# A change to a kernel

A Trainium2 kernel in Tile. Each change is traced through the code before it is run; then its result is given, and at the end why.

## The inputs

From the reference program:

~~~python
D_MODEL = 1024
BATCH = 1
SEQ = 1024
DEPTH = 2
N_MEM = 256
D_MIX = D_MODEL
GROUP_WIDTH = D_MIX // 4
HEAD_DIM = 64
N_HEADS = GROUP_WIDTH // HEAD_DIM
RET_QK_DIM = HEAD_DIM // 2
RET_CHUNK = 128
RW_DECAY_LORA = 64
RW_A_LORA = 64
RW_GATE_LORA = 128
RW_DECAY_SCALE = math.exp(-0.5)
RW_GN_EPS = 64e-5
SSM_STATE = 128
SSM_GROUPS = 2
SSM_CONV = 4
SSM_CHUNK = 128
SSM_XBC = GROUP_WIDTH + 2 * SSM_GROUPS * SSM_STATE
DSA_KV_DIM = HEAD_DIM
IDX_HEADS = 4
IDX_DIM = 32
DSA_TOPK_MAX = 256
DSA_QBLOCK = 128
X_HEADS = 4
X_HEAD_DIM = D_MODEL // X_HEADS
D_FF = 2816
FFN_CONV = 3
ROPE_THETA = 10000.0
NORM_EPS = 1e-6
RET_SPLITS = (N_HEADS * RET_QK_DIM, N_HEADS * RET_QK_DIM, GROUP_WIDTH, GROUP_WIDTH)
RW_SPLITS = (GROUP_WIDTH, GROUP_WIDTH, GROUP_WIDTH, RW_DECAY_LORA, RW_A_LORA, RW_GATE_LORA)
SSM_SPLITS = (GROUP_WIDTH, SSM_XBC, N_HEADS)
DSA_SPLITS = (GROUP_WIDTH, DSA_KV_DIM, DSA_KV_DIM, IDX_HEADS * IDX_DIM, IDX_DIM, IDX_HEADS)
N_IN = sum(GROUP_COLS)
~~~

The reference program's inputs, by name, type and shape:

~~~text
x: float32 [1, 1024, 1024]
mem: float32 [1, 256, 1024]
norm_mix: float32 [2, 1024]
w_in: float32 [2, 1024, 3368]
rwkv_mu: float32 [2, 1024]
rwkv_w0: float32 [2, 256]
rwkv_w2: float32 [2, 64, 256]
rwkv_a0: float32 [2, 256]
rwkv_a2: float32 [2, 64, 256]
rwkv_g2: float32 [2, 128, 256]
rwkv_k_k: float32 [2, 256]
rwkv_k_a: float32 [2, 256]
rwkv_r_k: float32 [2, 4, 64]
rwkv_ln_w: float32 [2, 256]
rwkv_ln_b: float32 [2, 256]
ssm_conv_w: float32 [2, 4, 768]
ssm_conv_b: float32 [2, 768]
ssm_dt_bias: float32 [2, 4]
ssm_a_log: float32 [2, 4]
ssm_d: float32 [2, 4]
ssm_norm: float32 [2, 256]
idx_k_norm: float32 [2, 32]
w_out: float32 [2, 1024, 1024]
norm_cross: float32 [2, 1024]
norm_mem: float32 [2, 1024]
wq_x: float32 [2, 1024, 1024]
wk_x: float32 [2, 1024, 1024]
wv_x: float32 [2, 1024, 1024]
wo_x: float32 [2, 1024, 1024]
norm_ffn: float32 [2, 1024]
w_up: float32 [2, 1024, 5632]
ffn_conv_w: float32 [2, 3, 2816]
ffn_conv_b: float32 [2, 2816]
w_down: float32 [2, 2816, 1024]
norm_final: float32 [1024]
~~~

## The kernel

This version passes the check below. Parts that the changes do not touch are left out, as marked.

~~~python
import math
from contextlib import ExitStack, nullcontext
from itertools import chain, islice
import numpy as np
import concourse.bass as bass
import concourse.tile as tile
from concourse import mybir
F32 = mybir.dt.float32
F32R = mybir.dt.float32r
BF16 = mybir.dt.bfloat16
I32 = mybir.dt.int32
AF = mybir.ActivationFunctionType
OP = mybir.AluOpType
AX = mybir.AxisListType
PSUM = bass.MemoryType.PSUM
# ... lines 16 to 35 left out
def _cols():
    ret0, rw0, ssm0, dsa0 = 0, 768, 1792, 2820
    tiles = []
    for j in range(8):
        tiles.append(rw0 + np.arange(128) + 128 * j)
    dq = dsa0 + np.arange(256).reshape(4, 2, 32)
    tiles.append(dq[:, 0].reshape(-1))
    tiles.append(dq[:, 1].reshape(-1))
    iq = dsa0 + 384 + np.arange(128).reshape(4, 2, 16)
    tiles.append(np.concatenate([iq[:, 0].reshape(-1), iq[:, 1].reshape(-1)]))
    dk = dsa0 + 256 + np.arange(64)
    ik = dsa0 + 512 + np.arange(32)
    tiles.append(np.concatenate([dk, ik, ik[16:], ik[:16]]))
    for base in (ret0, ret0 + 128):
        r = base + np.arange(128).reshape(4, 2, 16)
        tiles.append(np.concatenate([r[:, 0].reshape(-1), r[:, 1].reshape(-1)]))
    for j in range(2):
        tiles.append(ret0 + 512 + 128 * j + np.arange(128))
    for j in range(8):
        tiles.append(ssm0 + 128 * j + np.arange(128))
    tok = np.concatenate([
# ... lines 57 to 64 left out
def _vec_layout():
    at = 0
    for name, n in [("nmix", 8), ("ncross", 8), ("nffn", 8), ("nmem", 8), ("mu", 8), ("w0", 2),
                    ("a0", 2), ("kk", 2), ("ka", 2), ("rk", 2), ("lnw", 2), ("lnb", 2), ("cw", 24),
# ... lines 69 to 74 left out
def _consts():
    c = {}
    pos = np.arange(T, dtype=np.float32)
    def angle(half):
        inv = np.float32(10000.0) ** (-np.arange(half, dtype=np.float32) / np.float32(half))
        return (pos[:, None] * inv.astype(np.float32)[None, :]).astype(np.float32).astype(np.float64)
# ... lines 81 to 106 left out
    m[:, 2:4] = np.concatenate([sc < tc, sc <= tc, sc <= tc, (sc > tc) & (sc // 16 != tc // 16)], 1).reshape(128, 2, 128)
# ... lines 108 to 121 left out
def prep(inp):
    g = {k: np.asarray(v) for k, v in inp.items()}
    out = {}
    tiles, tok = _cols()
    def slabs(w, cols):
        o = np.empty((L, len(cols), 128, KC, len(cols[0])), np.float32)
        for l in range(L):
            for j, cc in enumerate(cols):
# ... lines 130 to 144 left out
    for f in range(NF):
        ups.append(np.arange(128) + 128 * f)
        ups.append(FF + np.arange(128) + 128 * f)
# ... lines 148 to 160 left out
    put("kk", g["rwkv_k_k"], 2)
# ... lines 162 to 167 left out
    put("d", np.repeat(g["ssm_d"], 64, axis=1), 2)
    put("sn", g["ssm_norm"], 2)
    ikg = g["idx_k_norm"]
    put("ikg", np.tile(ikg, (1, 4)), 1)
    put("ikgs", np.tile(np.concatenate([ikg[:, 16:], ikg[:, :16]], 1), (1, 4)), 1)
    put("fcw", g["ffn_conv_w"].reshape(L, 3 * FF), 66)
    put("fcb", g["ffn_conv_b"], 22)
    vec[:, :, VEC["dtb"]:VEC["dtb"] + 4] = g["ssm_dt_bias"][:, None, :]
# ... lines 176 to 186 stand in the diff
    def __getitem__(self, ix):
        return self.parts[ix[1]][(ix[0],) + tuple(ix[2:])]
class K:
    def __init__(self, ctx, tc, a, out, dbg=None):
        self.tc, self.nc, self.a, self.out, self.dbg = tc, tc.nc, a, out, dbg
        pool = lambda name, bufs, **kw: ctx.enter_context(tc.tile_pool(name=name, bufs=bufs, **kw))
        self.cp = pool("cp", 1)
        self.lp = pool("lp", 1)
        self.hp = pool("hp", 8)
        self.hn = pool("hnp", 8)
        self.ap_ = pool("actp", 6)
        self.wr = pool("wr", 3)
        self.ws = pool("ws", 2)
        self.op = pool("op", 1)
        self.pa = pool("pa", 4, space=PSUM)
        self.pt = self.pa
        self.pr = pool("pr", 2, space=PSUM)
# ... lines 204 to 217 stand in the diff
        self.mm(out, wl, xh, False, stop)
    def slab(self, src, n=1024):
        with self.urgent():
            raw = self.wr.tile([128, 1024], F32, name="wraw", tag="wraw")
            with self.tc.issue_after(self.first.ins) if 0 < len(self.loads) < 4 else nullcontext():
                self.loads.append(self.nc.sync.dma_start(raw[:, :n], src))
            hi = self.ws.tile([128, 1024], F32R, name="whi", tag="whi")
            lo = self.ws.tile([128, 1024], F32R, name="wlo", tag="wlo")
            self.hilo(hi[:, :n], lo[:, :n], raw[:, :n])
        return Slab(hi, lo)
    def after(self, n):
        return self.tc.issue_after(self.loads[n].ins)
    def dram(self, name, shape, dt=F32):
        return self.dp.tile(list(shape), dt, name=name, tag=name)
    def bc(self, ap, n):
        return ap.to_broadcast([ap.shape[0], n])
    def rsq(self, pool, src, n, scale, eps, name, bufs=None):
        r = pool.tile([128, 16], F32, name=name, tag=name, **({"bufs": bufs} if bufs else {}))
        if isinstance(eps, float):
            self.nc.vector.tensor_scalar(r[:, :n], src, scale, eps, op0=OP.mult, op1=OP.add)
        else:
            self.nc.vector.scalar_tensor_tensor(r[:, :n].rearrange("p (a b) -> p a b", b=eps.shape[-1]),
                                                src.rearrange("p (a b) -> p a b", b=eps.shape[-1]), scale,
# ... lines 241 to 243 left out
    def setup(self):
# ... lines 245 to 248 left out
        for k in range(KC):
            t = self.hp.tile([128, TH], F32, name="h", tag="h")
            last = nc.sync.dma_start(t, a["xT"][k * 128:(k + 1) * 128, 0:TH])
            self.x0.append(t)
# ... lines 253 to 257 left out
    def setup2(self):
# ... lines 259 to 261 left out
        self.I = self.cm[:, 0, :]
# ... lines 263 to 265 left out
        self.mk = self.cm[:, 2:4, :].rearrange("p a b -> p (a b)")
# ... lines 267 to 269 left out
        nc.scalar.copy(self.Ur, ur[:, :128])
# ... lines 271 to 282 left out
        self.I2 = self.cp.tile([128, 64], F32, name="I2")
        for o in (0, 64):
            nc.gpsimd.tensor_copy(self.I2[o:o + 64], self.cm[o:o + 64, 0, o:o + 64])
        self.causr = self.cp.tile([128, 128], F32R, name="causr")
        nc.scalar.copy(self.causr, self.causal)
    def V(self, name, n=1, l=None, j=0):
        at = VEC[name] + j
# ... lines 290 to 292 left out
    def sq_acc(self, acc, x, k, eng=None):
# ... lines 294 to 297 left out
        else:
            s = self.op.tile([128, TH], F32, name="sq", tag="tmp", bufs=6)
            nc.scalar.activation(s[:, :n], x, AF.Square)
            (eng or (nc.vector if k == KC - 1 else nc.gpsimd)).tensor_tensor(out=acc, in0=acc, in1=s[:, :n], op=OP.add)
    def rstd(self, acc, n, nfeat, side=False):
# ... lines 303 to 308 left out
    def rstd_bc(self, r, n):
        bcp = self.pt.tile([128, 512], F32, name="rbc", tag="acc")
        for t in range(n // 128):
            self.mm(bcp[:, t * 128:(t + 1) * 128], self.bc(r[:, t:t + 1], 128), self.I)
        return bcp
    def gained(self, x, gname, l, k, dst=None):
# ... lines 315 to 317 left out
        self.nc.vector.scalar_tensor_tensor(hl[:, 1, :], x, g, hl[:, 0, :].bitcast(F32), op0=OP.mult, op1=OP.subtract)
        return hl
    def urgent(self):
        return self.tc.high_priority(offset=URGENT)
    def load_h(self, l, hf, own=None):
        src = self.a["xT"][:, hf * TH:(hf + 1) * TH] if l == 0 else self.spill[hf]
        hs = []
        for k in range(KC):
            t = (own or self.hp).tile([128, TH], F32, name="h", tag="h", bufs=KC)
            with nullcontext() if l or own else self.after(8):
                (self.nc.scalar if l else self.nc.sync).dma_start(t, src[k * 128:(k + 1) * 128, :])
            hs.append(t)
        return hs
    def proj(self, l, hf):
# ... lines 332 to 335 left out
        else:
# ... lines 337 to 339 left out
            for k in range(KC):
                hn.append(self.gained(hs[k], "nmix", l, k))
# ... lines 342 to 355 left out
        for item in order:
# ... lines 357 to 362 left out
            for j in js:
                w = self.slab(self.a["win"][l, J[name] + j])
                ps = self.pa.tile([128, TH], F32, name="pacc", tag="acc")
# ... lines 366 to 368 left out
                if name == "ds" and j <= behind:
                    late.append((ps, g[name][j]))
# ... lines 371 to 375 left out
                    with self.urgent():
                        if j == behind - 1:
                            r = self.rstd(acc, TH, D, behind > 1)
                        elif j == behind:
                            nc.scalar.copy(rb, self.rstd_bc(r, TH))
# ... lines 381 to 388 left out
    def proj_tok(self, l, hn, r, dst):
        pss = [(self.pa if t < 2 else self.pt).tile([128, 512], F32, name="ptok", tag="acc")
               for t in range(4)]
        for k0, kn in ((0, 3), (3, 3), (6, 2)):
            w = self.slab(self.a["wtok"][l, :, k0 * NTOK:(k0 + kn) * NTOK], kn * NTOK)
            for t in range(4):
                for i in range(kn):
                    k = k0 + i
                    hi, lo = hn[k][:, 0, t * 128:(t + 1) * 128], hn[k][:, 1, t * 128:(t + 1) * 128]
                    self.mm3(pss[t][:, :NTOK], hi, lo, w[:, 0, i * NTOK:(i + 1) * NTOK],
# ... lines 399 to 403 left out
    def memkv_steps(self, l):
        nc = self.nc
        n = NMEM
        ms = [self.ap_.tile([128, 4, n], F32, name="act", tag="act") for _ in range(2)]
        src = self.a["memT"].rearrange("(k p) t -> p k t", p=128)
        for i in range(2):
            with self.after(6):
                nc.sync.dma_start(ms[i], src[:, 4 * i:4 * i + 4, :])
        ms = [ms[k // 4][:, k % 4, :] for k in range(KC)]
        mn = [self.ap_.tile([128, 2, 2, n], F32R, name="act", tag="act") for _ in range(4)]
# ... lines 414 to 416 left out
        if l == 0:
# ... lines 418 to 420 left out
            self.rmem = self.lp.tile([128, 16], F32, name="rmem")
            self.rbm = self.lp.tile([128, n], F32, name="rbm")
            yield 1
            nc.vector.tensor_copy(self.rmem[:, 0:2], self.rstd(acc, n, D)[:, 0:2])
            nc.scalar.copy(self.rbm, self.rstd_bc(self.rmem, n)[:, :n])
# ... lines 426 to 455 left out
    def add_h(self, hs, o, ps, acc=None, norm=None, cs=slice(0, TH)):
# ... lines 457 to 474 left out
        return (own or self.op).tile([128, TH], F32, name="acc", tag="acc", bufs=2 if own else 1)
# ... lines 476 to 497 left out
        hn, acc = [], self.newacc(own)
        after = iter(after)
# ... lines 500 to 502 left out
        hn, acc = yield from self.cross(l, hn, acc, hs, "nffn")
        hn2 = []
        acc = yield from self.ffn(l, hf, hn, hs, acc, (hn2, "nmix", l + 1) if l + 1 < L else None)
        self.cur[hf] = hs, acc, hn2
    def cross(self, l, hn, acc, hs, gain):
# ... lines 508 to 560 left out
        def attend(h, PT):
            xo = []
            kv = self.slab(self.kv[l][h, :, 512:1024], 512)
            for d in range(2):
# ... lines 565 to 572 left out
                xo.append(x)
            return xo
        def out(hp, xo, os):
            for o in os:
                s = self.slab(self.a["wo2"][l, hp, o])
                for o2 in range(2):
                    ps = self.pa.tile([128, TH], F32, name="pacc", tag="acc")
# ... lines 580 to 588 left out
        acc, hn2 = self.newacc(self.own), []
        q.append(query(0, 1))
# ... lines 591 to 595 left out
        q.append(query(1, 1))
# ... lines 597 to 606 left out
        q.append(query(2, 1))
# ... lines 608 to 612 left out
        q.append(query(3, 1))
# ... lines 614 to 626 left out
    def ffn(self, l, hf, hn, hs, acc, norm):
# ... lines 628 to 630 left out
        for n in GROUPS:
            groups.append(list(range(f, f + n)))
            f += n
        us = {}
        def up(f):
            nonlocal rb
            pss = []
            for i in range(2):
                s = self.slab(self.a["wup"][l, 2 * f + i])
                ps = self.pa.tile([128, TH], F32, name="pacc", tag="acc")
# ... lines 641 to 643 left out
                pss.append(ps)
                if f == 0:
                    with self.urgent():
                        if i == 0:
                            self.rs = self.rstd(acc, TH, D)
                        else:
                            rb = self.newacc(self.own)
                            nc.scalar.copy(rb, self.rstd_bc(self.rs, TH))
# ... lines 652 to 667 left out
            nc.scalar.activation(th, c, AF.Tanh, scale=0.5)
# ... lines 669 to 675 left out
        for gi, g in enumerate(groups):
# ... lines 677 to 686 left out
                acc = self.op.tile([128, TH + 2], F32, name="acc", tag="gs", bufs=2)[:, :TH]
            parts = [slice(0, TH // 2), slice(TH // 2, TH)] if last and self.own else [slice(0, TH)]
            fin = iter(())
            for cs in parts:
                w = cs.stop - cs.start
                for o in range(0, 8, 2):
                    pair = []
                    for o2 in range(2):
                        s = self.slab(self.a["wdn"][l, o + o2, :, g[0] * 128:(g[0] + n) * 128], n * 128)
                        ps = self.pa.tile([128, TH], F32, name="pacc", tag="acc")[:, :w]
                        pair.append((s, ps))
                        for i, f in enumerate(g[:-1]):
# ... lines 699 to 701 left out
                    for o2, (s, ps) in enumerate(pair):
# ... lines 703 to 711 left out
    def finish(self, hf, hs, acc, cs=slice(0, TH)):
# ... lines 713 to 726 left out
    def left(self, l, hf):
        yield from self.need(l, hf, "rw0")
        if hf == 0:
            self.layer_consts(l)
            self.S[l] = self.lp.tile([128, 2, 64], F32, name="S", tag="S", bufs=3)
            self.nc.gpsimd.memset(self.S[l], 0.0)
        self.SP = self.dram(f"sp{l}{hf}", [2, 128, 5, TH])
# ... lines 734 to 736 left out
        self.WC = self.lp.tile([128, 2, 8], F32, name="WC", tag="WC", bufs=2)
# ... lines 738 to 763 left out
    def rw_shift(self, dst, raw, l, hf, c0, tiles):
        nc = self.nc
        for i, j in enumerate(tiles):
# ... lines 767 to 774 left out
                    nc.gpsimd.memset(raw[:, i, 0:1], 0.0)
        n = len(tiles)
        nc.gpsimd.tensor_tensor(out=dst, in0=raw[:, 0:n, 0:256], in1=raw[:, 0:n, 1:257], op=OP.subtract)
        for i, j in enumerate(tiles):
            nc.vector.scalar_tensor_tensor(dst[:, i, :], dst[:, i, :], self.V("mu", 1, l, j), raw[:, i, 1:257],
                                           op0=OP.mult, op1=OP.add)
    def rw_gates(self, l, hf, qr):
# ... lines 782 to 790 stand in the diff
        self.gl = gl
    def rw_pre(self, l, hf, qr, p):
        nc, R = self.nc, self.RT
        vec, ts, tt, stt, act = nc.vector, nc.vector.tensor_scalar, nc.vector.tensor_tensor, \
            nc.vector.scalar_tensor_tensor, nc.scalar.activation
        cs = slice(qr * 256, qr * 256 + 256)
        ps = lambda nm: self.pr.tile([128, 2, 256], F32, name=nm, tag="pr")
        x = R("x", [3, 256], bufs=1 if hf else 2)
        self.rw_shift(x, R("raw", [3, 257], bufs=1 if hf else 2), l, hf, qr * 256, (p, 2 + p, 4 + p))
# ... lines 800 to 807 stand in the diff
        gp = ps("gp")
        self.mm(gp[:, 0, :], self.g2[:, pc], self.gl)
        bg = R("bg", [2, 256])
        nc.scalar.copy(bg[:, 1, :], gp[:, 0, :])
        ts(sg, sg, 1.0, None, op0=OP.add)
        kf = R("kf", [256])
        act(kf, ta, AF.Identity, scale=self.hka[:, l, p:p + 1], bias=self.hkb[:, l, p:p + 1])
        tt(out=kf, in0=kf, in1=k, op=OP.mult)
        act(ta, ta, AF.Identity, scale=0.5, bias=0.5)
        kk, sq = R("kk", [256]), R("sq", [256])
        nc.scalar.mul(kk, k, self.V("kk", 1, l, p))
        act(sq, kk, AF.Square)
# ... lines 820 to 825 left out
        for t in range(2):
            self.mm(nb[:, 0, t * 128:(t + 1) * 128], rx[:, t * 128:(t + 1) * 128], self.I)
        tt(out=kk, in0=kk, in1=nb[:, 0, :], op=OP.mult)
        cum, wx, W = R("cum", [256]), R("wx", [256]), R("W", [256])
        for t in range(0, 256, 64):
            vec.tensor_tensor_scan(cum[:, t:t + 64], sg[:, t:t + 64], sg[:, t:t + 64], 0.0, op0=OP.add, op1=OP.max)
        tt(out=wx, in0=cum, in1=sg, op=OP.subtract)
        act(W, cum, AF.Exp, scale=-0.5 * RW_C)
        act(wx, wx, AF.Exp, scale=-0.5 * RW_C)
# ... lines 835 to 844 stand in the diff
        stt(sq, r, self.V("rk", 1, l, p), kf, op0=OP.mult, op1=OP.mult)
        pb = ps("rpb")
        self.mm(pb[:, 0, :], self.cm[:, 4, :], sq)
        tt(out=bg[:, 0, :], in0=pb[:, 0, :], in1=v, op=OP.mult)
# ... lines 849 to 854 stand in the diff
                self.mm(am[e][kb, t, :], o_[o, 2, ts_], o_[o, 0, ts_])
        for e in range(2):
            tt(out=ab[:, :, e, :], in0=am[e], in1=self.mk[:, 0:64].rearrange("p (o t) -> p o t", o=1)
               .to_broadcast([128, 2, 64]), op=OP.mult)
        for b in range(2):
            nc.sync.dma_start(self.mats(self.nd, 8 * qr + 4 * p, 4, b),
                              ab[64 * b:64 * b + 64].rearrange("s t e c -> s (t e) c"))
    def rw_inverse(self):
        nc, R, nd = self.nc, self.RT, self.nd
        tt = nc.vector.tensor_tensor
# ... lines 865 to 869 left out
        for t in range(1, 16):
            tt(out=tmp[:, 0:t, 0:t], in0=Xb[:, 0:t, 0:t],
               in1=N[:, 0:t, t:t + 1].rearrange("p s o -> p o s").to_broadcast([128, t, t]), op=OP.mult)
            nc.vector.tensor_reduce(Xb[:, 0:t, t:t + 1], tmp[:, 0:t, 0:t], axis=AX.X, op=OP.add)
# ... lines 874 to 876 left out
        self.XD = xd
    def mats(self, d, m, n, b):
        return bass.AP(tensor=d.tensor, offset=d.offset + m * MP + b * 64 * 129, ap=[[128, 64], [MP, n], [1, 64]])
    def rw_unit(self, l, u):
        nc, R = self.nc, self.RT
        tt, stt, copy = nc.vector.tensor_tensor, nc.vector.scalar_tensor_tensor, nc.scalar.copy
# ... lines 883 to 897 stand in the diff
            for e, c, o, ck, kb in TILES:
# ... lines 899 to 977 stand in the diff
        yield 8
# ... lines 979 to 984 stand in the diff
                    self.mm(sp[o, 2 * c + p, :], F[o, c, p, :], S[o, p, :])
                for e in range(2):
# ... lines 987 to 994 stand in the diff
        for e in range(2):
            nc.sync.dma_start(self.YD[:, 64 * e:64 * e + 64, u * 128:(u + 1) * 128].rearrange("p d t -> d p t"),
                              y[64 - 64 * e:128 - 64 * e])
        yield 6
    def head_bc(self, x, r, n):
        self.nc.vector.tensor_copy(x.rearrange("p (a o) -> p a o", a=n),
                                   r[:, 0:n].rearrange("p (a o) -> p a o", o=1).to_broadcast([128, n, 64]))
        return x
    def rw_out(self, l, hf, qr, p):
        nc, R = self.nc, self.RT
        ts, tt, stt = nc.vector.tensor_scalar, nc.vector.tensor_tensor, nc.vector.scalar_tensor_tensor
        ps = lambda nm: self.pr.tile([128, 512], F32, name=nm, tag="pr")
# ... lines 1007 to 1012 left out
        stt(y, mp[:, 0:256], -1.0 / 64, y, op0=OP.mult, op1=OP.add)
# ... lines 1014 to 1021 left out
        for t in range(2):
            self.mm(nb[:, t * 128:(t + 1) * 128], rx[:, t * 128:(t + 1) * 128], self.I)
        tt(out=y, in0=y, in1=nb[:, 0:256], op=OP.mult)
        nc.scalar.activation(y, y, AF.Identity, scale=self.V("lnw", 1, l, p), bias=self.V("lnb", 1, l, p))
        tt(out=y, in0=y, in1=bg[:, 0, :], op=OP.add)
        tt(out=sq, in0=y, in1=bg[:, 1, :], op=OP.mult)
        nc.sync.dma_start(self.MO[l, hf][1][p][:, cs], sq)
    def ssd(self, l, hf, xp, psum, ptag):
        nc = self.nc
        ts, tt, stt, act = nc.vector.tensor_scalar, nc.vector.tensor_tensor, \
            nc.vector.scalar_tensor_tensor, nc.scalar.activation
        def R(name, shape, dt=F32, bufs=None):
            return xp.tile([128] + shape, dt, name="s_" + name, tag="s_" + name, bufs=bufs)
# ... lines 1035 to 1038 left out
        tt(out=d3(dt), in0=d3(dt), in1=self.V("dtb", 4, l).rearrange("p (o h) -> p o h", o=1)
           .to_broadcast([128, 4, 4]), op=OP.add)
# ... lines 1041 to 1044 left out
        tt(out=z, in0=z, in1=e, op=OP.mult)
        tt(out=z2, in0=z, in1=z, op=OP.mult)
# ... lines 1047 to 1050 left out
        tt(out=s, in0=s, in1=z, op=OP.mult)
        stt(dt, dt, 0.0, s, op0=OP.max, op1=OP.add)
        la = R("la", [n])
        tt(out=d3(la), in0=d3(dt), in1=self.aneg[:, l, :].rearrange("p (o h) -> p o h", o=1)
           .to_broadcast([128, 4, 4]), op=OP.mult)
# ... lines 1056 to 1061 left out
        for qr in range(2):
# ... lines 1063 to 1066 left out
            for j in range(6):
# ... lines 1068 to 1078 left out
                for i in range(3):
                    stt(cv, raw[:, i:i + 256], self.V("cw", 1, l, 6 * i + j), cv, op0=OP.mult, op1=OP.add)
                th = R("t1", [256], bufs=4)
                act(th, cv, AF.Tanh, scale=0.5)
                dst = xs[:, j, :] if j < 2 else th
                stt(dst, th, 1.0, cv, op0=OP.add, op1=OP.mult)
                if j < 2:
                    nc.scalar.mul(dst, dst, 0.5)
                else:
                    nc.scalar.mul(BC[:, 0, j - 2, :], dst, 0.5)
                    stt(BC[:, 1, j - 2, :], dst, 0.5, BC[:, 0, j - 2, :].bitcast(F32), op0=OP.mult, op1=OP.subtract)
# ... lines 1090 to 1095 left out
            act(sq, zs, AF.Tanh, scale=0.5)
            stt(zs, sq, 1.0, zs, op0=OP.add, op1=OP.mult)
            for p in range(2):
                stt(y[:, p, :], xs[:, p, :], self.V("d", 1, l, p), y[:, p, :], op0=OP.mult, op1=OP.add)
            stt(y, y, 0.5, zs, op0=OP.mult, op1=OP.mult)
# ... lines 1101 to 1107 left out
            for t in range(2):
                self.mm(nb[:, t * 128:(t + 1) * 128], self.bc(rs[:, t:t + 1], 128), self.I)
            for p in range(2):
                stt(sq[:, p, :], y[:, p, :], self.V("sn", 1, l, p), nb[:, 0:256], op0=OP.mult, op1=OP.mult)
            nc.sync.dma_start(self.MO[l, hf][2].rearrange("j p t -> p j t")[:, :, c0:c0 + 256], sq)
    def ssd_chunk(self, l, R, BC, xs, y, dt, lhl, cd, c, ci, psum, ptag):
        nc = self.nc
        tt, act = nc.vector.tensor_tensor, nc.scalar.activation
# ... lines 1116 to 1129 left out
        nc.scalar.copy(lx, lhl[:, :, 4 * c:4 * c + 4].bitcast(F32).rearrange("p i (h o) -> p i h o", o=1)
                       .to_broadcast([128, 2, 4, 64]))
# ... lines 1132 to 1137 left out
        for p in range(2):
            nc.tensor.transpose(xt[:, p, :], xs[:, p, sl], self.I)
        bt = R("bt", [2, 2, 128], F32R)
        btp = px("btp")
        for i in range(2):
            for g in range(2):
                nc.tensor.transpose(btp[:, 2 * i + g, :], BC[:, i, g, sl].bitcast(F32), self.I)
        nc.scalar.copy(bt.rearrange("p a b t -> p (a b) t"), btp)
        v = R("t1", [4, 64], bufs=4)
        tt(out=v, in0=xt[:, 0:2, :].rearrange("p a (b d) -> p (a b) d", b=2),
           in1=dt[:, 4 * c:4 * c + 4].rearrange("p (h o) -> p h o", o=1).to_broadcast([128, 4, 64]), op=OP.mult)
# ... lines 1149 to 1151 left out
        tt(out=v, in0=v, in1=E[:, :, 127:128].to_broadcast([128, 4, 64]), op=OP.mult)
# ... lines 1153 to 1157 left out
        tt(out=cm, in0=cb[:, 0:2, :], in1=cau.rearrange("p (o t) -> p o t", o=1).to_broadcast([128, 2, 128]),
           op=OP.mult)
        sc = E.rearrange("p (g e) t -> p g e t", g=2)
        tt(out=sc, in0=sc,
           in1=cm.rearrange("p g (o t) -> p g o t", o=1).to_broadcast([128, 2, 2, 128]), op=OP.mult)
# ... lines 1163 to 1175 left out
        for e in range(2):
            o = slice(64 * e, 64 * e + 64)
            src = yi.rearrange("p (g e) t -> p g e t", g=2)[o, :, e, :]
            if St is not None:
                tt(out=y[o, :, sl], in0=src, in1=ec[o], op=OP.add)
            else:
                nc.vector.tensor_copy(y[o, :, sl], src)
        sp = px("ssp")
        for g in range(2):
            self.mm3(sp[:, g, :], bt[:, 0, g], bt[:, 1, g], vd[:, 0, 2 * g:2 * g + 2, :], vd[:, 1, 2 * g:2 * g + 2, :])
        S2 = self.lp.tile([128, 4, 64], F32, name="SSf", tag="SSf", bufs=2)
        spv = sp[:, 0:2, :].rearrange("p g (e d) -> p (g e) d", e=2)
        if St is None:
            nc.vector.tensor_copy(S2, spv)
        else:
            tt(out=S2, in0=St[0], in1=cd[:, 4 * c:4 * c + 4].rearrange("p (h o) -> p h o", o=1)
               .to_broadcast([128, 4, 64]), op=OP.mult)
            tt(out=S2, in0=S2, in1=spv, op=OP.add)
        Sr = self.lp.tile([128, 2, 4, 64], F32R, name="SSr", tag="SSr", bufs=1)
        self.hilo(Sr[:, 0], Sr[:, 1], S2)
        self.SS[l] = (S2, Sr)
    def ret(self, l, hf, xp, quarters, psum, ptag):
        nc = self.nc
        ts, tt, stt, act = nc.vector.tensor_scalar, nc.vector.tensor_tensor, \
            nc.vector.scalar_tensor_tensor, nc.scalar.activation
        w = 256
        def R(name, shape, dt=F32, tag=None):
            tag = tag or name
            return xp.tile([128] + shape, dt, name="e_" + tag, tag="e_" + tag)
# ... lines 1205 to 1254 left out
    def ret_chunk(self, l, R, qm, kh, z, gt, ci, w, psum, ptag):
        nc = self.nc
        tt = nc.vector.tensor_tensor
# ... lines 1258 to 1263 left out
        sp = px("esc")
        self.mm3(sp, kh[:, 0, sl], kh[:, 1, sl], qm[:, 0, :, sl], qm[:, 1, :, sl])
        sc = R("sc", [4, 128])
        tt(out=sc, in0=sp, in1=self.causal.rearrange("p (o t) -> p o t", o=1).to_broadcast([128, 4, 128]), op=OP.mult)
# ... lines 1268 to 1270 left out
        kt = R("kt", [2, 128], F32R)
# ... lines 1272 to 1294 left out
        S2 = self.lp.tile([128, 256], F32, name="RSf", tag="RSf", bufs=2)
# ... lines 1296 to 1305 left out
        tt = self.nc.vector.tensor_tensor
        tt(out=x, in0=x, in1=c, op=OP.mult)
        tt(out=w, in0=w, in1=s, op=OP.mult)
        tt(out=x, in0=x, in1=w, op=OP.add)
    def dsa(self, l, hf):
        nc, xp = self.nc, self.xp
        ts, tt, stt, act = nc.vector.tensor_scalar, nc.vector.tensor_tensor, \
            nc.vector.scalar_tensor_tensor, nc.scalar.activation
        def R(name, shape, dt=F32, bufs=None):
            return xp.tile([128] + shape, dt, name="d_" + name, tag="d_" + name, bufs=bufs)
# ... lines 1316 to 1335 left out
        def stack(dst, x, mcol):
            hi = R("Q", [2, 4, 128], F32R)[:, 0].rearrange("p a b -> p (a b)")
# ... lines 1338 to 1355 left out
        stt(w, w, self.V("ikgs", 1, l), s, op0=OP.mult, op1=OP.mult)
        tt(out=x, in0=x, in1=w, op=OP.add)
        tt(out=x, in0=x, in1=nb, op=OP.mult)
# ... lines 1359 to 1378 left out
        for i in range(2):
# ... lines 1380 to 1384 left out
            tt(out=o, in0=o, in1=o2, op=OP.add if i else OP.subtract)
# ... lines 1386 to 1393 left out
        for B in blocks:
            n = (B + 1) * 128
            SC[B] = R(f"SC{B % 4}", [n])
            if B < 2:
                nc.gpsimd.memset(SC[B], 0.0)
                nc.gpsimd.tensor_copy(SC[B][:, n - 128:], self.cm[:, 5, :])
        big = [B for B in blocks if B >= 2]
        rls, ri = R("P", [2, T]).rearrange("p a (b t) -> p (a b) t", b=2), 0
        for B in big:
            n, t0 = (B + 1) * 128, (B % 4) * 128
            IQ = R("Q", [2, 4, 128], F32R)[:, 0]
# ... lines 1405 to 1409 left out
            for s0 in range(0, n, 512):
                m = min(512, n - s0)
                for h in range(4):
                    ps = self.px.tile([128, 512], F32, name="isc", tag="px")
                    self.mm(ps[:, :m], IQ[:, h, :], IK[:, s0:s0 + m])
                    iwh = iw[:, B % 4, h:h + 1]
                    if h == 0:
                        ts(SC[B][:, s0:s0 + m], ps[:, :m], 0.0, iwh, op0=OP.max, op1=OP.mult)
                    else:
                        rl, ri = rls[:, ri, :], (ri + 1) % 4
                        act(rl[:, :m], ps[:, :m], AF.Relu)
                        stt(SC[B][:, s0:s0 + m], rl[:, :m], iwh, SC[B][:, s0:s0 + m], op0=OP.mult, op1=OP.add)
            tt(out=SC[B][:, n - 128:], in0=SC[B][:, n - 128:], in1=self.cm[:, 5, :], op=OP.add)
# ... lines 1423 to 1431 left out
        v = R("ob", [256]).rearrange("p (a b) -> p a b", a=4)
# ... lines 1433 to 1441 left out
        for B in blocks:
            self.dsa_attend(l, hf, R, B, SC[B], K1, VV, qq)
            yield 8 + 3 * B
    def dsa_select(self, R, SC, big):
        nc = self.nc
        ts, tt, stt = nc.vector.tensor_scalar, nc.vector.tensor_tensor, nc.vector.scalar_tensor_tensor
# ... lines 1448 to 1452 left out
        sm, smx, pre, cand, add = (R(nm, [4], I32) for nm in ("sm", "smx", "pre", "cand", "add"))
# ... lines 1454 to 1468 left out
        stt(gt0[:, :na], cnt[:, :na], k, gt0[:, :na], op0=OP.is_ge, op1=OP.mult)
# ... lines 1470 to 1473 left out
        for b in range(30, -1, -1):
            stt(cand[:, :nb], pre[:, :nb], 1 << b, smx[:, :nb], op0=OP.bitwise_or, op1=OP.bitwise_xor)
# ... lines 1476 to 1483 left out
            stt(pre[:, :nb], add[:, :nb], b, pre[:, :nb], op0=OP.logical_shift_left, op1=OP.bitwise_or)
            yield 1.2 * nb
        tt(out=pre[:, :na], in0=pre[:, :na], in1=keep[:, :na], op=OP.bitwise_and)
        tt(out=cand[:, :nb], in0=pre[:, :nb], in1=sm[:, :nb], op=OP.bitwise_xor)
# ... lines 1488 to 1493 left out
        tt(out=lo16[:, :na], in0=lo16[:, :na], in1=add[:, :na], op=OP.add)
        ts(add[:, :na], lo16[:, :na], 0x10000, None, op0=OP.bitwise_and)
        tt(out=hi16[:, :na], in0=hi16[:, :na], in1=add[:, :na], op=OP.add)
        stt(pre[:, :na], lo16[:, :na], 0xFFFF, hi16[:, :na], op0=OP.bitwise_and, op1=OP.bitwise_or)
        tt(out=cand[:, :na], in0=pre[:, :na], in1=sm[:, :na], op=OP.bitwise_xor)
# ... lines 1499 to 1502 left out
        for i in range(nb):
            B = big[i]
            n = (B + 1) * 128
            thr = cand[:, i:i + 1].bitcast(F32)
            e, cu = P[:, 0, :n], P[:, 1, :n]
            ts(e, SC[B], thr, None, op0=OP.is_equal)
            nc.vector.tensor_tensor_scan(cu, e, e, 0.0, op0=OP.add, op1=OP.max)
            stt(cu, cu, cnt[:, i:i + 1], e, op0=OP.is_gt, op1=OP.mult)
            stt(cu, SC[B], thr, cu, op0=OP.is_ge, op1=OP.subtract)
            ts(SC[B], cu, -1.0, 3.0e38, op0=OP.add, op1=OP.mult)
    def dsa_attend(self, l, hf, R, B, bias, K1, VV, qq):
        nc = self.nc
        ts, act = nc.vector.tensor_scalar, nc.scalar.activation
        n, t0 = (B + 1) * 128, (B % 4) * 128
        Q = R("Q", [2, 4, 128], F32R)
        for o in range(2):
            for a in range(2):
                for i in range(2):
                    r = 64 * a + 32 * i
                    nc.sync.dma_start(Q[r:r + 32, o].bitcast(F32), qq[a ^ o, i, :, t0:t0 + 128].rearrange("(h i) t -> i h t", h=4))
        for pairs in ((0, 1),) if 2 * n <= T else ((0,), (1,)):
            PP = R("P", [2, T])
            Ps = {p: PP[:, :, (p - pairs[0]) * TH:] for p in pairs}
            for p in pairs:
                P = Ps[p]
                mx = R("mx", [2, 4], bufs=2)
                for e in range(2):
                    h = 2 * p + e
                    prev = -3.4e38
                    for ci, s0 in enumerate(range(0, n, 512)):
                        m = min(512, n - s0)
                        lg = self.px.tile([128, 512], F32, name="dlg", tag="px")
                        for o in range(2):
                            self.mm(lg[:, :m], Q[:, o, h, :], K1[:, s0:s0 + m], o == 0, o == 1)
# ... lines 1537 to 1546 left out
            for i, p in enumerate(pairs):
                for s0 in range(0, B + 1, 2):
                    k = min(2, B + 1 - s0)
                    tp = self.px.tile([128, 2, 2, 128], F32, name="dtp", tag="px")
                    for j in range(k):
                        for e in range(2):
                            nc.tensor.transpose(tp[:, j, e, :], Ps[p][:, e, (s0 + j) * 128:(s0 + j + 1) * 128], self.I)
                    pt = R("pt", [2, 2, 256], F32R)
                    self.hilo(pt[:, 0, :k], pt[:, 1, :k], tp[:, :k].rearrange("p j e t -> p j (e t)"))
                    for j in range(k):
                        s = s0 + j
                        v = VV[:, s].rearrange("p i d -> p (i d)")
                        self.mm(ov[:, i, :], v, pt[:, 0, j], s == 0, False)
                        self.mm(ov[:, i, :], v, pt[:, 1, j], False, s == B)
            ob = R("ob", [len(pairs), 256])
            nc.scalar.copy(ob, ov[:, :len(pairs)])
            for i, p in enumerate(pairs):
                for j in range(2):
                    nc.sync.dma_start(self.MO[l, hf][3][2 * j + p].rearrange("(e d) t -> d e t", e=2)[:, :, t0:t0 + 128],
# ... lines 1566 to 1575 stand in the diff
            yield from self.dsa(l, hf)
        if hf == 0:
            yield from self.need(l, hf, "ss", "tok")
            with self.pool(f"ssd{l}{hf}", 1, "right") as xp:
                yield from self.ssd(l, hf, xp, self.px, "px")
            yield from self.need(l, hf, "rt")
            with self.pool(f"reta{l}{hf}", 1, "right") as xp:
# ... lines 1583 to 1586 left out
    def run(self):
        self.G, self.kv, self.S = {}, {}, {}
        nc = self.nc
        self.carry = self.lp.tile([128, NF, 2], F32, name="carry")
# ... lines 1591 to 1594 left out
    def step(self, jobs):
        while jobs:
            w = next(jobs[0][1], None)
            if w is not None:
                return w
            jobs.pop(0)
        return 0
    def paced(self, main):
        credit = [0.0, 0.0]
        for w in main:
            for i, jobs in enumerate(self.jobs):
                credit[i] = min(credit[i], 0) + RATE[i] * w
                while credit[i] > 0:
                    w2 = self.step(jobs)
                    if not w2:
                        break
                    credit[i] -= w2
    def drain(self, l, hf):
        for jobs in self.jobs:
            while jobs and jobs[0][0] <= (l, hf):
                self.step(jobs)
# ... lines 1616 to 1624 left out
    def clear_xd(self):
# ... lines 1626 to 1628 left out
        zz = self.op.tile([128, TH], F32, name="nt", tag="tmp", bufs=6)
        nc.gpsimd.memset(zz, 0.0)
        for i in range(2):
            for m in range(0, 16, 8):
                for b in range(2):
                    nc.scalar.dma_start(self.mats(self.xd[i], m, 8, b), zz[0:64].rearrange("p (h t) -> p h t", h=8))
    def schedule(self):
# ... lines 1636 to 1641 left out
        self.jobs = [[(x, f(*x)) for x in halves] for f in (self.left, self.right)]
# ... lines 1643 to 1648 left out
        with self.pool("late", 1, "left") as self.own:
            for _ in O(1, 1, self.own, self.finish(0, *self.cur[0][:2])):
# ... lines 1651 to 1665 left out
~~~

## The check

Each version is built for the chip and then run in the instruction-level simulator with its race detector on. The run must end, and the outputs must be finite and agree with the reference within bounds. A version can fail by a data race, a semaphore race, a deadlock, NaN or inf, wrong values, a read of memory that it has not written, or a refusal by the build. The simulator fills memory that was never written with NaN and refuses most reads of bytes that still belong to an earlier tile. Tile gives a tile its slot at its first write; tiles of one tag take their slots in the order in which the code first writes them, while other ready work may be reordered; a deadlock over slots is found when the kernel is built. The race detector takes semaphore waits and drains, with what follows from them, as order. Queue order serves between TensorE's matmuls and transposes, except in the row-tile case below; on another engine it does not order a compute instruction's write after an earlier compute instruction's read, whatever the distance. It also counts as data races, when nothing orders them, two engines on one PSUM bank and 32-partition quadrant, reads included; two matmuls from different row tiles of one tiling mode into one bank and quadrant; and two Pool instructions in which different Q7 cores both read or both write the same 16 partitions, the cores being counted from each operand's start partition. A wait on an engine's compute instruction covers its earlier compute instructions. Most reads of SBUF or PSUM bytes last written under another tensor's name are refused, padding included.

## Change 1, to the kernel above

~~~diff
--- before.py
+++ after.py
@@ -176,11 +176,13 @@
     vec[:, :, VEC["alog"]:VEC["alog"] + 4] = g["ssm_a_log"][:, None, :]
     vec[:, :, VEC["fin"]:VEC["fin"] + 8] = g["norm_final"].reshape(8, 128).T[None]
     out["vec"] = vec
+    none = np.zeros_like(g["rwkv_w2"])
     out["lora"] = np.concatenate([
-        np.concatenate([g["rwkv_w2"], g["rwkv_a2"]], axis=1), g["rwkv_g2"]], axis=2)
+        np.concatenate([g["rwkv_w2"], none], axis=1), np.concatenate([none, g["rwkv_a2"]], axis=1), g["rwkv_g2"]], axis=2)
     out.update(_consts())
     return {k: np.ascontiguousarray(v, dtype=np.float32) for k, v in out.items()}
 TILES = [(e, c, *(slice(64 * i, 64 * i + 64) for i in (e, c, c ^ e))) for e in range(2) for c in range(2)]
+SYNC = mybir.DependencyInfo(mybir.DependencyClass.Sync, mybir.DependencyReason.DATA)
 class Slab:
     def __init__(self, hi, lo):
         self.parts = hi, lo
@@ -204,14 +206,20 @@
         self.px = pool("px", 2, space=PSUM)
         self.dp = pool("dp", 1, space=DRAM)
         self.spill = {}
+        self.gate = ()
         self.setup()
     def hilo(self, hi, lo, src, lo_eng=None):
         self.nc.scalar.copy(hi, src)
         self.lo(lo, src, hi, lo_eng)
     def lo(self, lo, src, hi, eng=None):
-        (eng or self.nc.vector).tensor_tensor(out=lo, in0=src, in1=hi.bitcast(F32), op=OP.subtract)
+        return (eng or self.nc.vector).tensor_tensor(out=lo, in0=src, in1=hi.bitcast(F32), op=OP.subtract)
     def mm(self, out, lhsT, rhs, start=True, stop=True):
-        self.nc.tensor.matmul(out, lhsT=lhsT, rhs=rhs, start=start, stop=stop)
+        m = self.nc.tensor.matmul(out, lhsT=lhsT, rhs=rhs, start=start, stop=stop)
+        for x in self.gate:
+            self.tc.add_manual_dep(m.ins, x.ins.name, SYNC, reason="gate")
+        self.gate = ()
+    def gated(self, *ins):
+        self.gate = ins
     def mm3(self, out, wh, wl, xh, xl, start=True, stop=True):
         self.mm(out, wh, xh, start, False)
         self.mm(out, wh, xl, False, False)
@@ -782,9 +790,8 @@
         nc, R = self.nc, self.RT
         x2 = R("x2", [2, 256])
         self.rw_shift(x2, R("raw2", [2, 257]), l, hf, qr * 256, (6, 7))
-        self.wl = R("wl", [256])
-        nc.scalar.activation(self.wl[0:64], x2[0:64, 0, :], AF.Tanh)
-        self.al = x2[64:128, 0, :]
+        self.wa = x2[:, 0, :]
+        nc.scalar.activation(x2[0:64, 0, :], x2[0:64, 0, :], AF.Tanh)
         gl = x2[:, 1, :]
         nc.scalar.activation(gl, gl, AF.Tanh, scale=0.5)
         nc.vector.tensor_scalar(gl, gl, 0.5, 0.5, op0=OP.mult, op1=OP.add)
@@ -800,8 +807,8 @@
         r, k, v = x[:, 0, :], x[:, 1, :], x[:, 2, :]
         pc = slice(p * 128, (p + 1) * 128)
         pw, pg = ps("pw"), ps("pg")
-        self.mm(pw[:, 0, :], self.w2[0:64, pc], self.wl[0:64])
-        self.mm(pg[:, 0, :], self.w2[64:128, pc], self.al)
+        self.mm(pw[:, 0, :], self.w2[:, pc], self.wa)
+        self.mm(pg[:, 0, :], self.a2[:, pc], self.wa)
         sg, ta = R("sg", [256]), R("ta", [256])
         act(sg, pw[:, 0, :], AF.Tanh, scale=0.5, bias=self.hb[:, l, p:p + 1])
         act(ta, pg[:, 0, :], AF.Tanh, scale=0.5, bias=self.hb[:, l, 2 + p:3 + p])
@@ -835,10 +842,10 @@
         act(cum, cum, AF.Exp, scale=0.5 * RW_C)
         nc.scalar.copy(self.WC[:, p, 4 * qr:4 * qr + 4], W[:, 63::64])
         o_ = R("o", [4, 256])
-        stt(o_[:, 0, :], kk, -1.0, wx, op0=OP.mult, op1=OP.mult)
+        oa = stt(o_[:, 0, :], kk, -1.0, wx, op0=OP.mult, op1=OP.mult)
         tt(out=o_[:, 1, :], in0=r, in1=W, op=OP.mult)
         tt(out=kk, in0=kk, in1=ta, op=OP.mult)
-        tt(out=o_[:, 2, :], in0=kk, in1=cum, op=OP.mult)
+        ob = tt(out=o_[:, 2, :], in0=kk, in1=cum, op=OP.mult)
         tt(out=o_[:, 3, :], in0=kf, in1=cum, op=OP.mult)
         nc.sync.dma_start(self.SP[p, :, 0:4, cs], o_)
         nc.sync.dma_start(self.SP[p, :, 4, cs], v)
@@ -849,6 +856,7 @@
         nc.sync.dma_start(self.BG[p, :, :, cs], bg)
         ab = R("ab", [2, 2, 64])
         am = [self.pr.tile([128, 2, 64], F32, name="pab", tag="pr") for _ in range(2)]
+        self.gated(oa, ob)
         for t in range(2):
             for e, c, o, ck, kb in TILES:
                 ts_ = slice(t * 128 + c * 64, t * 128 + c * 64 + 64)
@@ -883,15 +891,14 @@
         ps = lambda nm: [self.pr.tile([128, 8, 64], F32, name=nm, tag="pr") for _ in range(2)]
         I2 = self.I2.rearrange("s (o c) -> s o c", o=1).to_broadcast([128, 2, 64])
         IN = R("IN", [2, 5, 128])
-        for p in range(2):
-            nc.sync.dma_start(IN[:, p], self.SP[p, :, :, u * 128:(u + 1) * 128])
+        got = [nc.sync.dma_start(IN[:, p], self.SP[p, :, :, u * 128:(u + 1) * 128]) for p in range(2)]
         if u % 2 == 0:
             self.X = R("X", [8, 64])
-            for b in range(2):
-                nc.sync.dma_start(self.X[64 * b:64 * b + 64], self.mats(self.XD, 4 * u, 8, b))
+            self.gotx = [nc.sync.dma_start(self.X[64 * b:64 * b + 64], self.mats(self.XD, 4 * u, 8, b)) for b in range(2)]
         X = lambda p, e: self.X[:, 4 * p + 2 * (u % 2) + e, :]
         B = R("B", [2, 24, 64])
         am = ps("am")
+        self.gated(*got)
         for p in range(2):
             for e, c, o, ck, kb in TILES:
                 self.mm(am[e][ck, p:p + 3:2, :], IN[o, p, 3, ck], IN[o, p, 0:2, ck])
@@ -899,79 +906,82 @@
                 self.mm(am[e][ck, 4 + p, :], IN[o, p, 2, ck], IN[o, p, 1, ck])
             for e, c, o, ck, kb in TILES:
                 self.mm(am[e][kb, 6 + p, :], IN[o, p, 0, ck], IN[o, p, 2, ck])
-        for e in range(2):
-            tt(out=B[:, e, 0:8, :].rearrange("s (i p) t -> s i p t", p=2), in0=am[e].rearrange("s (i p) t -> s i p t", p=2),
-               in1=self.mk.rearrange("s (i p t) -> s i p t", i=4, p=1).to_broadcast([128, 4, 2, 64]), op=OP.mult)
+        ready = [tt(out=B[:, e, 0:8, :].rearrange("s (i p) t -> s i p t", p=2), in0=am[e].rearrange("s (i p) t -> s i p t", p=2),
+                    in1=self.mk.rearrange("s (i p t) -> s i p t", i=4, p=1).to_broadcast([128, 4, 2, 64]), op=OP.mult)
+                 for e in range(2)]
         KA, KR, BR, AB = (lambda p, e, i=i: B[:, e, 2 * i + p, :] for i in range(4))
         tr = ps("tr")
         for i, jobs in enumerate((((0, 3), (1, 3), (0, 4)), ((0, 2), (1, 2), (1, 4)))):
             for j, (p, f) in enumerate(jobs):
                 nc.tensor.transpose(tr[i][:, 2 * j:2 * j + 2, :].rearrange("s a b -> s (a b)"), IN[:, p, f, :], self.I)
+        ready += [copy(B[:, i, 14:20, :], tr[i][:, 0:6, :]) for i in range(2)]
+        kt, bt, vt = (lambda p, e: B[:, 0, 14 + 2 * p + e, :]), (lambda p, e: B[:, 1, 14 + 2 * p + e, :]), (lambda p, e: B[:, p, 18 + e, :])
+        yield 8
+        un = ps("un")
+        self.gated(*ready, *self.gotx)
         for p in range(2):
             for e, c, o, ck, kb in TILES:
-                self.mm(tr[e][kb, 6 + p, :], IN[o, p, 0, ck], self.I2[o])
-        for i in range(2):
-            copy(B[:, i, 8:16, :], tr[i])
-        kt, bt, vt = (lambda p, e: B[:, 0, 8 + 2 * p + e, :]), (lambda p, e: B[:, 1, 8 + 2 * p + e, :]), (lambda p, e: B[:, p, 12 + e, :])
-        yield 8
-        un = ps("un")
+                self.mm(un[e][kb, p, :], IN[o, p, 0, ck], self.I2[o])
         for p in range(2):
             for e, c, o, ck, kb in TILES:
-                self.mm(un[e][ck, p, :], AB(p, e)[kb], X(p, e)[kb])
+                self.mm(un[e][ck, 4 + p, :], AB(p, e)[kb], X(p, e)[kb])
             for e, c, o, ck, kb in TILES:
                 self.mm(un[e][kb, 2 + p, :], KA(p, e)[ck], vt(p, e)[ck])
-        for e in range(2):
-            copy(B[:, e, 20:24, :], un[e][:, 0:4, :])
-            tt(out=B[:, e, 16:18, :], in0=un[e][:, 0:2, :], in1=I2, op=OP.add)
+        ready = [copy(B[:, e, 8:14, :], un[e][:, 0:6, :]) for e in range(2)]
+        inv = [tt(out=B[:, e, 20:22, :], in0=un[e][:, 4:6, :], in1=I2, op=OP.add) for e in range(2)]
         yield 6
         Z = R("Z", [2, 6, 64])
         zz = ps("zz")
+        self.gated(*ready)
         for p in range(2):
             for e, c, o, ck, kb in TILES:
-                self.mm(zz[e][ck, 3 * p:3 * p + 3, :], X(p, e)[kb], B[kb, e, 6 + p:23 + p:8, :])
-        copy(Z[:, 0], zz[0][:, 0:6, :])
-        nc.vector.tensor_copy(Z[:, 1], zz[1][:, 0:6, :])
+                self.mm(zz[e][ck, 3 * p:3 * p + 3, :], X(p, e)[kb], B[kb, e, 6 + p:11 + p:2, :])
+        ready = [copy(Z[:, 0], zz[0][:, 0:6, :]), nc.vector.tensor_copy(Z[:, 1], zz[1][:, 0:6, :])]
         yield 4
         G1 = R("G", [2, 4, 64], bufs=2)
         g1 = ps("g1")
+        self.gated(*ready, *inv)
         for p in range(2):
             for e, c, o, ck, kb in TILES:
-                self.mm(g1[e][kb, 2 * p:2 * p + 2, :], B[ck, e, 16 + p, :], Z[ck, e, 3 * p + 1:3 * p + 3, :])
+                self.mm(g1[e][kb, 2 * p:2 * p + 2, :], B[ck, e, 20 + p, :], Z[ck, e, 3 * p + 1:3 * p + 3, :])
             for e, c, o, ck, kb in TILES:
-                self.mm(g1[e][kb, 4 + p, :], Z[ck, e, 3 * p, :], B[ck, e, 20 + p, :])
+                self.mm(g1[e][kb, 4 + p, :], Z[ck, e, 3 * p, :], B[ck, e, 12 + p, :])
+        ready = []
         for e in range(2):
-            copy(G1[:, e], g1[e][:, 0:4, :])
-            tt(out=B[:, e, 18:20, :], in0=g1[e][:, 4:6, :], in1=I2, op=OP.add)
+            ready.append(copy(G1[:, e], g1[e][:, 0:4, :]))
+            ready.append(tt(out=B[:, e, 22:24, :], in0=g1[e][:, 4:6, :], in1=I2, op=OP.add))
         yield 4
         GG = R("G", [2, 4, 64], bufs=2)
         g2 = ps("g2")
+        self.gated(*ready)
         for p in range(2):
             for e, c, o, ck, kb in TILES:
-                self.mm(g2[e][ck, 2 * p:2 * p + 2, :], B[kb, e, 18 + p, :], G1[kb, e, 2 * p:2 * p + 2, :])
-        copy(GG[:, 0], g2[0][:, 0:4, :])
-        nc.vector.tensor_copy(GG[:, 1], g2[1][:, 0:4, :])
+                self.mm(g2[e][ck, 2 * p:2 * p + 2, :], B[kb, e, 22 + p, :], G1[kb, e, 2 * p:2 * p + 2, :])
+        ready = [copy(GG[:, 0], g2[0][:, 0:4, :]), nc.vector.tensor_copy(GG[:, 1], g2[1][:, 0:4, :])]
         yield 4
         QY, F, Ps = R("QY", [4, 128]), R("F", [2, 2, 64]), R("Ps", [2, 2, 64])
         Q, y = QY[:, 0:2], QY[:, 2:4]
         q = ps("q")
         BF = B.rearrange("s e i t -> s (e i) t")
+        self.gated(*ready)
         for p in range(2):
             for e, c, o, ck, kb in TILES:
                 self.mm(q[c][64 - 64 * e:128 - 64 * e, 2 + p, :], vt(p, e)[ck], KR(p, e)[ck], True, False)
             for e, c, o, ck, kb in TILES:
                 self.mm(q[c][64 - 64 * e:128 - 64 * e, 2 + p, :], GG[ck, e, 2 * p + 1, :], BR(p, e)[ck], False, True)
             for e, c, o, ck, kb in TILES:
-                i, j = 24 * e + 4 + p, 32 + 2 * p + e
+                i, j = 24 * e + 4 + p, 38 + 2 * p + e
                 self.mm(q[c][o, p:p + 5:4, :], GG[ck, e, 2 * p, :], BF[ck, i:j + 1:j - i, :])
             for e, c, o, ck, kb in TILES:
                 self.mm(q[c][o, 6 + p, :], kt(p, e)[ck], vt(p, e)[ck], True, False)
             for e, c, o, ck, kb in TILES:
                 self.mm(q[c][o, 6 + p, :], bt(p, e)[ck], GG[ck, e, 2 * p + 1, :], False, True)
         wc = lambda p, c: self.WC[:, p, 2 * u + c:2 * u + c + 1]
+        ready = []
         for c in range(2):
             ck = slice(64 * c, 64 * c + 64)
-            tt(out=F[:, c], in0=q[c][:, 4:6, :], in1=I2, op=OP.add)
-            tt(out=Q[:, :, ck], in0=q[c][:, 0:2, :], in1=IN[:, :, 1, ck], op=OP.add)
+            ready.append(tt(out=F[:, c], in0=q[c][:, 4:6, :], in1=I2, op=OP.add))
+            ready.append(tt(out=Q[:, :, ck], in0=q[c][:, 0:2, :], in1=IN[:, :, 1, ck], op=OP.add))
             for p in range(2):
                 nc.scalar.mul(Ps[:, c, p], q[c][:, 6 + p, :], wc(p, c))
             copy(y[:, :, ck], q[c][:, 2:4, :])
@@ -979,6 +989,7 @@
         S = self.S[l]
         sp, ys = ps("sp")
         for c in range(2):
+            self.gated(*ready)
             for p in range(2):
                 for e in range(2):
                     o = slice(64 * e, 64 * e + 64)
@@ -987,8 +998,7 @@
                     o = slice(64 * e, 64 * e + 64)
                     self.mm(ys[64 - 64 * e:128 - 64 * e, 2 * p + c, :], S[o, p, :], Q[o, p, 64 * c:64 * c + 64])
             S2 = self.lp.tile([128, 2, 64], F32, name="S", tag="S", bufs=3)
-            for p in range(2):
-                stt(S2[:, p], sp[:, 2 * c + p, :], wc(p, c), Ps[:, c, p], op0=OP.mult, op1=OP.add)
+            ready = [stt(S2[:, p], sp[:, 2 * c + p, :], wc(p, c), Ps[:, c, p], op0=OP.mult, op1=OP.add) for p in range(2)]
             S = S2
         self.S[l] = S
         tt(out=y, in0=ys[:, 0:4, :].rearrange("d (p c) t -> d p (c t)", p=2), in1=y, op=OP.add)
@@ -1566,10 +1576,10 @@
                                       ob[64 * j:64 * j + 64, i].rearrange("d (e t) -> d e t", e=2))
     def layer_consts(self, l):
         nc = self.nc
-        self.lo_w = self.lp.tile([128, 512], F32, name="lora", tag="lora", bufs=1)
+        self.lo_w = self.lp.tile([128, 768], F32, name="lora", tag="lora", bufs=1)
         with self.after(5):
             nc.sync.dma_start(self.lo_w, self.a["lora"][l])
-        self.w2, self.g2 = self.lo_w[:, 0:256], self.lo_w[:, 256:512]
+        self.w2, self.a2, self.g2 = (self.lo_w[:, i:i + 256] for i in (0, 256, 512))
     def right(self, l, hf):
         yield from self.need(l, hf, "ds")
         with self.pool(f"dsa{l}{hf}", 1, "right") as self.xp:
~~~

### Trace

1. Hunks in order.
- `prep`: `lora` becomes `[w2;0] | [0;a2] | g2`, 768 columns.
- `SYNC`, `gate`, `gated`: the first `mm` after `gated(...)` gets Sync edges to the named instructions; `lo` returns its instruction.
- `rw_gates`: tile `wl` goes; Tanh runs in place on `x2[0:64, 0, :]`; `wa` is all 128 partitions.
- `rw_pre`: `pw`, `pg` (tag `pr`) become K=128 matmuls; `oa`, `ob` gate `pab`.
- `rw_unit`: DMA handles are kept; `B` rows are renumbered; the `IN`×`I2` matmuls move from `tr` to `un[e][kb, p]`; the `AB`×`X` product moves to `un` slots 4+p; gates stand before each group.
- `layer_consts`: `lo_w` grows from 512 to 768 fp32 columns.

2. LoRA values. `w2` is [L,64,256]. Columns 0:256 hold `w2` on rows 0:64 and zeros below; columns 256:512 hold zeros over `a2`; columns 512:768 hold `g2`. `self.wa` rows 0:64 hold tanh of the shifted input, rows 64:128 the raw `a` input. So `pw = w2ᵀ·tanh + 0·al` and `pg = 0·tanh + a2ᵀ·al`. Could a zero meet NaN? `rw_shift` writes all 128 partitions of `x2` under that name, so every factor is finite and both products keep their old values. The in-place Tanh is a tracked read and write of `x2`, and the next ScalarE instruction touches `x2[:, 1, :]`, other bytes.

3. Space. `lo_w` goes from 2048 to 3072 bytes per partition; `wl` frees 1024 bytes in the `R` pool. The pools differ and the total cannot be formed from the printed lines. `un` and `tr` stay [128,8,64] fp32, one 2 KiB bank each, two slots of `pr`.

4. Rows of `B`, writers before readers.
- 0:8 masked `am`: KA 0,1; KR 2,3; BR 4,5; AB 6,7.
- 14:20 from `tr[i][:, 0:6]`: transpose job j fills slots 2j, 2j+1. Old row 8+s is now 14+s, so `kt` 14+2p+e, `bt` 14+2p+e in half 1 and `vt` 18+e (old 12+e) agree. Slots 6,7 of `tr` are no longer written and no longer read.
- 8:14 from `un[e][:, 0:6]`: 8+p is the `IN`ᵀ block (old 14+p), 10+p is `KA`×`vt` (old 22+p), 12+p is `AB`×`X` (old 20+p). TILES gives (e,c,o,ck,kb) = (0,0,lo,lo,lo), (0,1,lo,hi,hi), (1,0,hi,lo,hi), (1,1,hi,hi,lo), so for each e both `kb` and `ck` cover both halves and all six slots are fully written.
- 20:22 `inv` (old 16:18), 22:24 (old 18:20).

5. Readers. `zz`: the old slice `6+p:23+p:8` gave 6+p, 14+p, 22+p; the new `6+p:11+p:2` gives 6,8,10 for p=0 and 7,9,11 for p=1, the same three blocks in order. `g1` reads 20+p and 12+p, `g2` reads 22+p; each matches step 4. `BF`: `bt(p,e)` sits at flat row 24+14+2p+e = 38+2p+e. For e=0,p=0: i=4, j=38; for e=1,p=1: i=29, j=41, below 48. The indices all land on their old data.

6. Gates and cycles. Every gated instruction is traced before the matmul that waits on it. On odd `u`, `gotx` names the DMAs of the previous unit, long issued. Does a gate wait on something needing a later matmul? `ready` before `un` holds the `am` and `tr` evacuations; `ready` before `zz` holds the `un` copies, which also free the `pr` slots that `zz` takes. `inv` releases them too and depends only on `un`. `self.gate` is consumed by the next `mm` in the same generator step, since no `yield` lies between `gated` and `mm`. The edges all point backwards in trace order, so they form no cycle. The definition of `add_manual_dep` is not printed; the argument order is taken as "first waits on second".

7. Row tiles into one bank. The Trainium skill, page "PSUM — Partial Sum Buffer", states that two TensorE writes from different row tiles of one tiling mode into one bank and quadrant collide, and that it is up to software to synchronise them. The check says queue order does not serve there. Row tile is the operands' start partition; the output half gives the quadrants.

Moved group, `un[e][kb, p]` from `IN[o]`, `I2[o]`:
- un0 lo ← row lo
- un0 hi ← row lo
- un1 hi ← row hi
- un1 lo ← row hi

Following groups, `un[e][ck, 4+p]` from `[kb]` and `un[e][kb, 2+p]` from `[ck]`:
- `AB`×`X`: un0 lo ← lo, un0 hi ← hi, un1 lo ← hi, un1 hi ← lo
- `KA`×`vt`: un0 lo ← lo, un0 hi ← hi, un1 hi ← lo, un1 lo ← hi

Compare. un0 lo: always row lo. un1 lo: always row hi. un0 hi: row lo from the moved group, row hi afterwards. un1 hi: row hi from the moved group, row lo afterwards. All are 64×64 tiles, one tiling mode.

8. Is that pattern already in the passing code? `am[e]` uses row `o` throughout, one row tile per bank. In `zz`, zz0 lo←lo, hi←hi, zz1 lo←hi, hi←lo, one row tile per bank half. `g1`, `g2` likewise. `q[c]` always uses row `ck`. `sp` has o←o and `ys` has the opposite half←o, each fixed. The old `un` was consistent by step 7. The old place of the moved group was `tr[e]`, shared only with full 128×128 transposes, a different tiling mode. The passing layout keeps one row tile per bank half everywhere; the move into `un` is the first printed place that breaks it.

9. Does anything order the pair? At u=0, matmul 2 of the moved group writes `un[0][64:128, 0]` from row lo, matmul 6 writes `un[0][64:128, 1]` from row lo, and matmul 10 writes `un[0][64:128, 4]` from row hi. The slots differ, but that does not decide it: Tile gives two TensorE instructions queue order only. `self.gated(*ready, *self.gotx)` binds only matmul 1, because `mm` clears `self.gate`. Matmul 10 needs `AB` and `X`, whose producers do not follow matmuls 2 or 6. No wait on TensorE's own completion stands between them, and the `un` evacuations come after all 24. If Tile reorders them, the pair is still unsynchronised. The same holds for `un[1][64:128]`, matmuls 3 and 7 against 12.

10. Remaining places. `start=True` on each `un` matmul clears bits only, and none of them accumulates, so values survive. The gates before `g1`, `g2`, `q` and `sp` only add order. `S2` stays two `stt` writes, and the c=1 gate waits on them.

11. Weighing. Data indices and LoRA values hold, and no cycle was found. A space refusal or a complaint about the manual Sync edge is possible but not shown. The row-tile conflict in `un[0]` and `un[1]`, partitions 64:128, follows from the printed lines on every schedule and is met in the first `rw_unit`. The forecast is a PSUM bank conflict reported as a data race.

Verdict before the run: it fails with a data race (chance of passing: 12 in 100).

### Result

The version failed with a data race.

~~~text
PsumBankConflict: PSUM bank conflict (core 0): PE WRITE(un_1969) and the earlier PE WRITE(un_1969) both use PSUM bank 4, partitions 64-95, and nothing orders them: the earlier instruction is PE instruction #920 and engine PE is only synchronized with PE instructions through #914. PSUM collision: two Tensor Engine matmuls from different row tiles (stationary operands at SBUF partitions 0 and 64, tiling mode 64x64) write the same PSUM bank quadrant (partitions 64-127 and 64-127) without ordering. The PE array runs different row tiles of one tiling mode concurrently; on trn2 this is NRT error 1004 (PSUM_COLLISION) at 4 or more fp32 columns per matmul and silently wrong sums at 1-2 columns.
Prior Instruction I-1976 :  PE Matmult out=[dt.float32@un_1969_set+32832:[[512, 64], [1, 64]]] in=[dt.float32@I2_207_set:[[64, 64], [1, 64]], dt.float32@r_IN_1924_set+704:[[1280, 64], [1, 64]]] start_tensor_calc=True stop_tensor_calc=True tile_size=(64, 64) tile_position=(0, 64) 
Current Instruction I-1980 :  PE Matmult out=[dt.float32@un_1969_set+33024:[[512, 64], [1, 64]]] in=[dt.float32@r_X_1927_set+32768:[[512, 64], [1, 64]], dt.float32@r_B_1930_set+196992:[[3072, 64], [1, 64]]] start_tensor_calc=True stop_tensor_calc=True tile_size=(64, 64) tile_position=(64, 64) 
~~~

## Trying a fix

Step 7 of the trace already found this. The earlier I-1976 is the p=1, e=0, c=1 product of `IN` and `I2`, row tile 0, into `un[0]`; the current I-1980 is `AB`×`X` with p=0, e=0, c=1, row tile 64, both on partitions 64-127. Bank `un[c]` suits every product.

~~~diff
--- before.py
+++ after.py
@@ -922,5 +922,5 @@
         for p in range(2):
             for e, c, o, ck, kb in TILES:
-                self.mm(un[e][kb, p, :], IN[o, p, 0, ck], self.I2[o])
+                self.mm(un[c][kb, p, :], IN[o, p, 0, ck], self.I2[o])
         for p in range(2):
             for e, c, o, ck, kb in TILES:
@@ -928,5 +928,6 @@
             for e, c, o, ck, kb in TILES:
                 self.mm(un[e][kb, 2 + p, :], KA(p, e)[ck], vt(p, e)[ck])
-        ready = [copy(B[:, e, 8:14, :], un[e][:, 0:6, :]) for e in range(2)]
+        ready = [copy(B[:, e, 10:14, :], un[e][:, 2:6, :]) for e in range(2)]
+        ready += [copy(B[kb, e, 8:10, :], un[c][kb, 0:2, :]) for e, c, o, ck, kb in TILES]
         inv = [tt(out=B[:, e, 20:22, :], in0=un[e][:, 4:6, :], in1=I2, op=OP.add) for e in range(2)]
         yield 6
~~~

With `un[c]`, bank 0 takes low from low and high from high, bank 1 low from high and high from low, as the other two groups do, whatever their order. The four half copies put each block back at `B[kb, e, 8:10]`, so `zz` reads the same data, and all six copies stand in its gate. No tile grows. What remains is a later fault that this one hid, such as in the gates of later units; none is seen. Chance of passing: 85 in 100.

The patched version passed the check.

The run confirms that the 64×64 products in `un` no longer collide. The patch cures the fault; it was not run on a chip. The moved group stays in `un` and the gates remain, but two evacuation copies become six. No other printed place needs mending. "Bank `un[c]` suits every product" holds for the moved group only: the other two groups stay in `un[e]`, and `AB`×`X` in `un[c]` would collide with it.

## Why change 1 failed

The rule that decides the case stands in the message and in the Trainium skill, "PSUM — Partial Sum Buffer": different row tiles of one tiling mode must not write one bank and quadrant unsynchronised.

Before the change the moved products went to `tr[e]`. There each bank received the single row tile `o`, beside full-array transposes of another tiling mode, and each half of `un[e]` saw one row tile.

A chip would be harmed whenever the writes overlap: at 64 columns the skill gives error 1004 (not run on a chip).

The trace in hindsight. Steps 7 and 9 decided it. Step 3 could not form the space total, and step 6 took the argument order of `add_manual_dep` as given. The run reached the simulator, so the build accepted both the larger `lo_w` and the Sync edges. The `un[1]` conflict (matmuls 3 and 7 against 12) follows from the code but was not reported, and the patched version does not have it. The LoRA layout and the new rows of `B`, with 8:10 now filled by half copies, gave values within bounds in the patched version's run.

To carry over. When a matmul that uses part of the array is moved into another PSUM tile, list for each bank and 32-partition quadrant the start partition of the operands and the tiling mode of every matmul that writes it. Two different row tiles of one tiling mode on one bank and quadrant need an order by waits, direct or through another engine, or by a drain, so that the later matmul starts after the earlier one has completed. The gate here gave none, since it named only producers of operands, all issued without regard to the moved matmuls. Another way is to put the product in a bank whose quadrants take no other row tile of its tiling mode.
